# A change to a kernel

A Trainium2 kernel in raw Bass. Each change is traced through the code before it is run; then its result is given, and at the end why.

## The inputs

From the reference program:

~~~python
D_MODEL = 1024
BATCH = 1
SEQ = 256
DEPTH = 1
DEC_BATCH = 8
DEC_SEQ = 1
PAST_LEN = 2048
PAGE_SIZE = 128
N_MEM = 256
SSM_HEADS = 16
SSM_HEAD_DIM = 64
SSM_INNER = SSM_HEADS * SSM_HEAD_DIM
SSM_STATE = 128
SSM_GROUPS = 4
SSM_CONV = 4
SSM_CONV_DIM = SSM_INNER + 2 * SSM_GROUPS * SSM_STATE
SSD_CHUNK = 128
SC_WIDTH = D_MODEL
SC_CONV = 3
IN_PROJ_DIM = SSM_INNER + SSM_CONV_DIM + SSM_HEADS + 3 * SC_WIDTH + 2 * D_MODEL
XA_HEADS = 4
XA_HEAD_DIM = D_MODEL // XA_HEADS
N_EXPERTS = 32
TOP_K = 4
D_FF = D_MODEL
SWIGLU_LIMIT = 7.0
SWIGLU_ALPHA = 1.702
MOE_BLOCK = 128
EPS = 1e-6
kernel_name = 'hybrid_ssd_shortconv_memxattn_moe_step'
~~~

The reference program's inputs, by name, type and shape:

~~~text
x_prompt: float32 [1, 256, 1024]
x_sample: float32 [8, 1, 1024]
mem_prompt: float32 [1, 256, 1024]
state_ssm: float32 [1, 8, 16, 64, 128]
state_mamba_conv: float32 [1, 8, 3, 2048]
state_short_conv: float32 [1, 8, 2, 1024]
cache_mem_k: float32 [1, 8, 256, 4, 256]
cache_mem_v: float32 [1, 8, 256, 4, 256]
norm_mix: float32 [1, 1024]
w_in: float32 [1, 1024, 8208]
w_mconv: float32 [1, 4, 2048]
b_mconv: float32 [1, 2048]
dt_bias: float32 [1, 16]
a_log: float32 [1, 16]
d_skip: float32 [1, 16]
norm_ssm: float32 [1, 1024]
w_sconv: float32 [1, 3, 1024]
w_out: float32 [1, 1024, 1024]
norm_xattn: float32 [1, 1024]
norm_mem: float32 [1, 1024]
w_xq: float32 [1, 1024, 1024]
w_xk: float32 [1, 1024, 1024]
w_xv: float32 [1, 1024, 1024]
w_xo: float32 [1, 1024, 1024]
norm_moe: float32 [1, 1024]
w_router: float32 [1, 1024, 32]
b_router: float32 [1, 32]
w_gate_up: float32 [1, 32, 1024, 2048]
b_gate_up: float32 [1, 32, 2048]
w_down: float32 [1, 32, 1024, 1024]
b_down: float32 [1, 32, 1024]
norm_final: float32 [1024]
~~~

## The kernel

This version passes the check below. Parts that the changes do not touch are left out, as marked.

~~~python
from contextlib import ExitStack
import concourse.bass as bass
from concourse import mybir
F32 = mybir.dt.float32
I32 = mybir.dt.int32
ALU = mybir.AluOpType
ACT = mybir.ActivationFunctionType
AX = mybir.AxisListType
P = 128
D = 1024
KB = D // P
TP, TS = 256, 8
T = TP + TS
TILES = [(0, 128), (128, 128), (256, 8)]
TILES_P = [(0, 128), (1, 128)]
H, HD, NST, G = 16, 64, 128, 4
CONV = 2048
XB = CONV // P
NM, XH = 256, 4
E, CAP, LIMIT, ALPHA = 32, 64, 7.0, 1.702
PAIRS, MAXP = E // 2, -(-T // CAP)
SLOTS, CW = 4, 512
EPS = 1e-6
A_, D_ = "act", "dve"
PLAN = [("xT", 8, A_), ("par0", 1, A_), ("rbc", 1, D_), ("xb", 4, A_), ("memT", 2, A_),
        ("xb", 1, A_), ("memT", 2, A_), ("xb", 1, A_), ("dt", 1, D_), ("par1", 1, A_), ("xb", 2, A_),
        ("mbc", 1, D_), ("xb", 1, A_), ("mst", 1, A_), ("xb", 1, A_), ("sst", 1, A_), ("xb", 1, A_), ("dtt", 1, D_),
        ("xb", 3, A_), ("acum", 1, D_), ("xb", 2, A_)]
PLAN += [("cc", 4, A_), ("cv", 2, D_), ("xs0", 1, D_), ("cv", 1, D_), ("xs0", 1, D_), ("cv", 1, D_),
         ("btok0", 1, A_), ("cc", 1, A_), ("xs1", 1, D_), ("cc", 1, A_), ("xs1", 1, D_), ("cc", 1, A_),
         ("btok1", 1, A_), ("cc", 1, A_), ("cv", 4, D_)]
def ssd_step(n):
    jobs = [("sc", 1, D_)] if n < 2 * G else []
    return jobs + ([("y", 1, D_)] if n >= 2 else [])
STEP_AT = {("cb", 2): 0, ("cb", 3): 1, ("cb", 5): 2, ("cb", 7): 3, ("z", 0): 4, ("z", 2): 5, ("z", 3): 6,
           ("z", 5): 7, ("z", 6): 8, ("z", 7): 9}
for _j in range(8):
    PLAN += [("cb", 1, D_)]
    if _j < 2:
        PLAN += [("sin", 1, A_)]
    PLAN += ssd_step(STEP_AT["cb", _j]) if ("cb", _j) in STEP_AT else []
for _j in range(8):
    PLAN += [("z", 1, A_)]
    PLAN += ssd_step(STEP_AT["z", _j]) if ("z", _j) in STEP_AT else []
PLAN += [("fin", 2, A_), ("dec", 1, D_), ("brow", 2, A_)]
for _j in range(4):
    PLAN += [("ga", 2, A_), ("kp", 1, A_)]
for _j in range(8):
    PLAN += [("gb", 1, A_)]
    if _j >= 4:
        PLAN += [("gn", 1, A_)]
PLAN += [("kT", 4, A_), ("vp", 2, A_), ("wo", 8, D_), ("q", 2, D_), ("h1ss", 1, A_), ("q", 3, D_), ("qr", 1, A_), ("att", 1, A_),
         ("qb", 2, D_), ("q", 1, D_), ("att", 1, A_), ("qb", 2, D_), ("q", 1, D_), ("qb", 2, D_), ("q", 1, D_),
         ("qb", 2, D_), ("pT", 2, A_), ("qr", 1, A_), ("att", 2, A_), ("qb", 2, D_), ("o", 1, A_), ("qb", 2, D_), ("vp", 1, A_),
         ("qb", 2, D_), ("o", 1, A_), ("qb", 2, D_), ("vp", 1, A_), ("sT", 1, D_), ("pT", 2, A_), ("o", 2, A_),
# ... lines 56 to 63 stand in the diff
        JOB[_n, _seen.get(_n, 0)] = len(WHO)
        NAMES.append((_n, _seen.get(_n, 0)))
        _seen[_n] = _seen.get(_n, 0) + 1
        BANK.append(_banks[0][_i % len(_banks[0])] if _banks else len(WHO) % 8)
        PREV.append(_last.get(BANK[-1]))
        _last[BANK[-1]] = len(WHO)
# ... lines 70 to 86 left out
def build(nc, a, outs):
    with ExitStack() as ctx:
        def sb(name, shape, dt=F32):
            return ctx.enter_context(nc.sbuf_tensor(name, shape, dt))
        def sem(name):
            return ctx.enter_context(nc.semaphore(name))
        bank = [ctx.enter_context(nc.psum_tensor(f"bank{i}", [P, 512], F32)) for i in range(8)]
        ring = sb("ring", [P, SLOTS, 8, CW])
        wide = sb("wide", [P, 64 * T + KB * NM])
        projT = wide[:, 0:64 * T].rearrange("p (a b) -> p a b", b=T)
# ... lines 97 to 101 left out
        gmoe = sb("gmoe", [P, 4, 2])
        id4 = sb("id4", [P, E])
# ... lines 104 to 107 left out
        ident, ones, uinc, ustr = (sb(n, [P, P]) for n in ("ident", "ones", "uinc", "ustr"))
# ... lines 109 to 117 left out
        small = sb("small", [P, 320])
        rinv = sb("rinv", [P, T])
# ... lines 120 to 125 left out
        kept_x = kept[:, 0:176].rearrange("p (b n) -> p b n", b=XB)
        kept_cv = kept[:, 176:256].rearrange("p (b n) -> p b n", b=KB)
        R0, Z, GA, SCC, SCV, SCB, GB = 0, 16, 24, 32, 40, 48, 56
# ... lines 129 to 137 left out
        mstate = projT[0:24, GB:GB + 8, 0:256]
        sstate = projT[0:16, GA:GA + 4, 0:256]
        r0 = region(R0, 16)
# ... lines 141 to 147 left out
        gbr = region(GB, 8)
# ... lines 149 to 152 left out
        yT = projT[:, SCB:SCB + 8, :]
        u = projT[:, SCV:SCV + 8, :]
# ... lines 155 to 162 left out
        gbs = projT[:, GB:GB + 8, :]
# ... lines 164 to 167 left out
        qT = projT[:, Z:Z + 8, :]
        oT = projT[:, GA:GA + 8, :]
        pr = region(SCC, 8)[:, 0:2048].rearrange("p (t h m) -> p t h m", t=2, h=4)
        pT = region(SCV, 8)[:, 0:2048].rearrange("p (h m t) -> p h m t", h=4, m=2)
        sqh = projT[:, GB:GB + 8, :]
        junk = gbr[:, 0:256]
        scs = gbr[:, 256:320]
        sPT = gbr[:, 320:384].rearrange("p (m c) -> p m c", m=2)
# ... lines 176 to 182 stand in the diff
            at[0] += n
            return moe[:, at[0] - n:at[0]]
        xtok = cut(3 * D).rearrange("p (t n) -> p t n", t=3)
        acc = cut(3 * D).rearrange("p (t n) -> p t n", t=3)
        selT = cut(3 * P).rearrange("p (t n) -> p t n", t=3)
        selG = cut(3 * P).rearrange("p (t n) -> p t n", t=3)
        xg = cut(KB * P).rearrange("p (k n) -> p k n", k=KB)
        gT = cut(T)
        onehot = cut(2 * P).rearrange("p (u n) -> p u n", u=2)
        mrows, srows = [xtok[64:75, 2, :], xtok[96:107, 2, :]], moe[0:10, at[0] + 4096:at[0] + 5120]
        first_acts = moe[:, at[0]:at[0] + 4096]
        gate, up, sig = (cut(D).rearrange("p (h n) -> p h n", h=2) for _ in range(3))
        actT = cut(KB * P).rearrange("p (k n) -> p k n", k=KB)
        ytok = cut(D)
        rkp = cut(3 * (MAXP + 1) * E).rearrange("p (t n) -> p t n", t=3)
        gts = cut(3 * E).rearrange("p (t n) -> p t n", t=3)
        lg = cut(3 * E).rearrange("p (t n) -> p t n", t=3)
        msk = cut(3 * E).rearrange("p (t n) -> p t n", t=3)
        eqm = cut(3 * E).rearrange("p (t n) -> p t n", t=3)
        cum = cut(3 * E).rearrange("p (t n) -> p t n", t=3)
        zer = cut(E)
# ... lines 204 to 209 stand in the diff
        MW, MB_, SW, NSSM, NMIX, NXA, NMEM, NMOE, NFIN = 0, 64, 80, 104, 112, 120, 128, 136, 144
        bank_filled, act_emptied, dve_emptied = sem("bank_filled"), sem("act_emptied"), sem("dve_emptied")
        act_step, dve_step, pool_step = sem("act_step"), sem("dve_step"), sem("pool_step")
        slot_full = [sem(f"slot_full{i}") for i in range(6)]
        moe_full = [sem(f"moe_full{i}") for i in range(9)]
# ... lines 215 to 222 left out
        names = ("consts_set", "ones_set", "x_summed", "x_root", "x_rms", "x_normed", "mem_summed", "mem_root", "mem_rms",
                 "mem_normed", "dsk_in", "dt_abs", "dt_exp", "dt_one", "dt_log", "a_exp", "dt_ready", "convolved", "conv_silu",
                 "cv_ready", "u_ready", "acum_read", "decay_out", "decay_used", "dw_exp", "xdte_ready", "seg_ready", "dcy_ready", "m_ready",
                 "ce_ready", "dec_ready", "state_new", "state_read", "z_silu", "gated", "u_squared",
                 "a_ready", "merged_ready", "h_squared", "h1_summed", "xn_ready",
                 "att_max", "probs_ready", "s_exp", "s_probs",
# ... lines 229 to 235 stand in the diff
        def filled(eng, name, k=0):
            i = JOB[name, k]
            eng.wait_ge(bank_filled, i + 1)
            return bank[BANK[i]]
        def emptied(eng, name, k=0):
            i = JOB[name, k]
            eng.wait_ge(act_emptied if WHO[i] == A_ else dve_emptied, emptied_before(i + 1, WHO[i]))
        def free_bank(pe, name, k=0):
            i = JOB[name, k]
            if PREV[i] is not None:
                w = WHO[PREV[i]]
                pe.wait_ge(act_emptied if w == A_ else dve_emptied, emptied_before(PREV[i] + 1, w))
            return bank[BANK[i]]
# ... lines 249 to 254 left out
        mslot += [x.rearrange("p (k n) -> p k n", k=8) for x in (
            first_acts, tokT[:].rearrange("p s a b -> p (s a b)")[:, 0:4096], wide[:, GB * T:GB * T + 4096])]
# ... lines 257 to 282 left out
        for name, _, i, _ in WEIGHTS:
# ... lines 284 to 318 left out
        def _(sp):
# ... lines 320 to 322 left out
            def early(i):
# ... lines 324 to 340 left out
                if i == 4:
                    sp.dma_start(gmoe[:], a["norm_moe"][0].rearrange("(s p m) -> p s m", p=P, m=2)).then_inc(S["bias_in"], 16)
                    for q in range(4):
                        sp.dma_start(bgu[32 * q:32 * q + 32, :], a["b_gate_up"][0][:, q * CW:q * CW + CW])\
                            .then_inc(S["bias_in"], 16)
                    sp.dma_start(brt[:], a["b_router"][0].partition_broadcast(P)).then_inc(S["bias_in"], 16)
                    sp.dma_start(wrt[:], a["w_router"][0].rearrange("(k p) n -> p k n", p=P)).then_inc(S["bias_in"], 16)
                    sp.dma_start(gfin[:], a["norm_final"].partition_broadcast(P)).then_inc(S["gfin_in"], 16)
            for i, (name, src, where, free) in enumerate(WEIGHTS):
# ... lines 350 to 370 left out
            def first_chunk(j):
                i = FIRST_SLOT[j]
                sp.dma_start(chunk_view(i, j), moe_chunk(0, j)).then_inc(moe_full[i], 16)
            filled(sp, "so", 0)
            for q in range(4):
                sp.dma_start(bgu_crossed[32 * q:32 * q + 32, :], a["b_gate_up"][0][:, (q ^ 1) * CW:(q ^ 1) * CW + CW])\
# ... lines 377 to 387 stand in the diff
                i, j = RING[(g - AHEAD) % 8], g % 12
                sp.dma_start(chunk_view(i, j), moe_chunk(pair, j)).then_inc(moe_full[i], 16)
            for g, done_stages in zip(range(AHEAD, AHEAD + 8), (1, 2, 3, 5, 6, 7, 8, 9)):
                sp.wait_ge(S["stage_done"], done_stages)
# ... lines 392 to 394 left out
            with sp.Fori(0, n * (PAIRS // 2) + (PAIRS // 2 - 1)) as it:
                for g in range(17, 41):
                    sp.wait_ge(S["stage_done"], it * 24 + (g - 7))
                    refill(g, (it * 2 + g // 12) % PAIRS)
            for g in range(12 * PAIRS - 7, 12 * PAIRS):
                sp.wait_ge(S["stage_done"], n * (12 * PAIRS) + (g - 7))
# ... lines 401 to 406 left out
            sp.dma_start(outs[0][0, 0:P, :], acc[:, 0, :]).then_inc(S["y_out"], 16)
            for h in range(2):
                sp.wait_ge(S["y_ready"], 2 + h)
                sp.dma_start(outs[0][0, P:2 * P, 512 * h:512 * h + 512], acc[:, 1, 512 * h:512 * h + 512])\
                    .then_inc(S["y_out"], 16)
            sp.wait_ge(S["y_ready"], 4)
            sp.dma_start(outs[1].rearrange("b s n -> (b s) n"), acc[0:TS, 2, :]).then_inc(S["y_out"], 16)
            sp.wait_ge(S["y_out"], 64)
        @block.gpsimd
        def _(pool):
            st = Steps(pool, pool_step)
            pool.memset(ones[:], 1.0).then_inc(S["ones_set"], 1)
            for m in (ident, uinc, ustr):
# ... lines 420 to 422 left out
            for m, op in ((uinc, ALU.is_ge), (ustr, ALU.is_gt)):
                st(pool.affine_select(out=m[:], in_=m[:], compare_op=op, fill=0.0, base=0,
                                      pattern=[[1, P]], channel_multiplier=-1))
            pool.iota(iota[:], pattern=[[1, CAP]], base=1, channel_multiplier=0,
# ... lines 427 to 463 left out
            pool.dma_start(outs[6][0, 0].rearrange("(m p) h d -> p m (h d)", p=P), vtok).then_inc(S["v_out"], 16)
            pool.wait_ge(S["k_out"], 16)
            pool.wait_ge(S["v_out"], 16)
# ... lines 467 to 469 left out
            for i in range(2):
                cols = slice(1024 * i, 1024 * i + 1024)
                pool.dma_start(outs[3][0, 0][:, cols], mrows[i][0:3, :]).then_inc(S["mrows_out"], 16)
                pool.dma_start(outs[8][0, :, 2, cols], mrows[i][3:11, :]).then_inc(S["mrows_out"], 16)
# ... lines 474 to 480 left out
        def _(s):
            st, done = Steps(s, act_step), InOrder(act_emptied, A_)
            def copy(out, in_, scale=1.0):
                return s.activation(out, in_, ACT.Copy, scale=scale)
# ... lines 485 to 496 left out
            def root(acc, col, n, sem_):
# ... lines 498 to 517 left out
            s.activation(alog[:], alog[:], ACT.Exp).then_inc(S["a_exp"], 1)
            s.wait_ge(S["dt_abs"], 1)
            s.activation(dw[:, 1], dw[:, 1], ACT.Exp, scale=-1.0).then_inc(S["dt_exp"], 1)
# ... lines 521 to 534 left out
            copy(kept_x, projT[:, R0:R0 + XB, T - 11:T]).then_inc(S["raw_kept"], 1)
# ... lines 536 to 542 left out
            s.activation(small[:, 64:112], small[:, 64:112], ACT.Exp).then_inc(S["dw_exp"], 1)
# ... lines 544 to 584 left out
            s.activation(dec, dec, ACT.Exp).then_inc(S["dec_ready"], 1)
# ... lines 586 to 588 left out
            s.activation(projT[:, Z:Z + 8, :], projT[:, Z:Z + 8, :], ACT.Silu).then_inc(S["z_silu"], 1)
# ... lines 590 to 616 left out
            for k in range(KB):
                emptied(s, "wo", k)
                copy(xnT[:, k, :], hT[:, k, :], pcol(NXA + k)).then_inc(S["xn_ready"], 1)
# ... lines 620 to 654 left out
            s.activation(sP, sP, ACT.Exp, bias=small[0:32, 32:33], accum_out=small[0:32, 33:34]).then_inc(S["s_exp"], 1)
# ... lines 656 to 658 left out
            def copy_so(i):
                move("so", i, stok[:, i // 2, i % 2 * 512:i % 2 * 512 + 512], 512)
            def copy_sx(i):
                b = filled(s, "sx", i)
                for j in range(2):
                    h = 2 * (i % 2) + j
                    ins = copy(oT[:, 2 * h:2 * h + 2, TP + i // 2 * 4:TP + i // 2 * 4 + 4],
# ... lines 666 to 669 left out
                done(ins, "sx", i)
# ... lines 671 to 678 left out
            s.activation(small[:, 300:301], eps[:], ACT.Sqrt)
            def raw_tokens(h):
                for t, n in TILES_P:
                    move("xtok", 3 * h + t, acc[0:n, t, 512 * h:512 * h + 512], 512, n)
                if h == 0:
# ... lines 684 to 689 stand in the diff
                if k < KB - 1:
                    copy(xnT[:, k, :], hT[:, k, :], pcol(NMOE + k)).then_inc(S["hg_ready"], 1)
                if k == 4:
                    raw_tokens(0)
            b = filled(s, "rs")
            s.wait_ge(S["rr_one"], 1)
            s.activation(rr[:, 0:2], b[:, 0:2], ACT.Sqrt, bias=eps[:, 0:1], scale=1.0 / D).then_inc(S["rr_root"], 1)
# ... lines 697 to 714 stand in the diff
                    copy(xgt[:, 512 * h:512 * h + 512], bank[4 + h][:, :]).then_inc(S["xgt_ready"], 1)
            def experts(at, first=False, final=False):
                def sigmoid(e):
                    s.wait_ge(S["g_ready"], at(2, e + 1))
                    s.activation(sig[:, e, :], gate[:, e, :], ACT.Sigmoid, scale=ALPHA).then_inc(S["sig_ready"], 1)
                def copy_turned(e):
                    s.wait_ge(S["turned"], at(2, e + 1))
                    copy(actT[:, 4 * e:4 * e + 4, :], bank[2 * e][:, :].rearrange("p (k n) -> p k n", k=4))\
                        .then_inc(S["actT_ready"], 1)
                def copy_y(e):
                    s.wait_ge(S["stage_done"], at(12, 10 + 2 * e))
                    for q in range(1 if final and e else 2):
                        copy(ytok[64 * e:64 * e + 64, 512 * q:512 * q + 512], bank[6 + e][64 * q:64 * q + 64, :])\
# ... lines 728 to 734 left out
                if first:
# ... lines 736 to 738 left out
            experts(first_pair, first=True)
# ... lines 740 to 745 left out
            s.activation(small[:, 301:302], eps[:], ACT.Sqrt)
            for i, t in enumerate((0, 1, 2)):
                n = TILES[t][1]
                s.wait_ge(S["tile_done"], i + 1)
                st(s.activation(xtok[0:n, t, :], acc[0:n, t, :], ACT.Square, accum_out=rfin[0:n, t:t + 1]))
# ... lines 751 to 753 left out
        def _(v):
            st, done = Steps(v, dve_step), InOrder(dve_emptied, D_)
            def bc(x, n):
                return x.unsqueeze(2).to_broadcast([x.shape[0], x.shape[1], n])
# ... lines 758 to 882 left out
            v.wait_ge(S["raw_kept"], 1)
# ... lines 884 to 899 left out
            v.tensor_copy(kept_cv, cv[:, :, T - 10:T]).then_inc(S["cv_kept"], 1)
# ... lines 901 to 913 left out
            def ssd_step(n):
# ... lines 915 to 940 left out
                if n >= 2:
                    c, g = divmod(n - 2, G)
                    cols = slice(c * P, c * P + P)
# ... lines 944 to 965 left out
            for i in range(TS):
# ... lines 967 to 970 left out
                rows = [bcr[i % 2][:, j].unsqueeze(2).to_broadcast([P, G, 2, P]) for j in range(2)]
# ... lines 972 to 974 left out
                v.tensor_tensor(out=by_group(prod), in0=rows[1], in1=by_group(s_), op=ALU.mult).then_inc(S["state_read"], 1)
# ... lines 976 to 1022 left out
            def probabilities(hh):
                for t in range(2):
# ... lines 1025 to 1028 left out
                    v.tensor_tensor(out=p, in0=p, in1=bc(r, 256), op=ALU.mult).then_inc(S["probs_ready"], 1)
            def sample_scores(n):
# ... lines 1031 to 1041 left out
                done(ins, "qb", n)
# ... lines 1043 to 1064 left out
            for n in range(10, 16):
                sample_scores(n)
            b = filled(v, "sT")
            st(v.tensor_reduce(small[0:32, 32:33], b[0:32, 0:256], AX.X, ALU.max, negate=True))
            done(v.tensor_copy(sP, b[0:32, 0:256]), "sT")
# ... lines 1070 to 1081 stand in the diff
            for k in range(KB):
                add_to_h("xo", k)
# ... lines 1084 to 1089 stand in the diff
                        st(ins)
                    else:
                        ins.then_inc(S["sq_summed"], 1)
                if k == 5:
                    router_scratch()
            v.wait_ge(S["rr_root"], 1)
            emptied(v, "rs")
            v.reciprocal(rr[:, 0:3], rr[:, 0:3]).then_inc(S["rr_ready"], 1)
            v.wait_ge(S["rr_ready"], 1)
            for t, (_, n) in enumerate(TILES):
                b = filled(v, "rt", t)
                done(v.scalar_tensor_tensor(out=lg[0:n, t], in0=b[0:n, 0:E], scalar=rr[0:n, t:t + 1],
                                            in1=brt[0:n, :], op0=ALU.mult, op1=ALU.add), "rt", t)
            emptied(v, "rt", 2)
# ... lines 1104 to 1106 left out
            fourth = top[:, :, 3:4].to_broadcast([P, 3, E])
            v.tensor_tensor(out=eqm, in0=lg, in1=fourth, op=ALU.is_equal)
            st(v.tensor_tensor(out=msk, in0=lg, in1=fourth, op=ALU.is_gt))
            st(v.tensor_reduce(need[:, 0:3], msk, AX.X, ALU.add))
# ... lines 1111 to 1114 left out
            st(v.tensor_tensor(out=cum, in0=cum, in1=bc(need[:, 0:3], E), op=ALU.is_le))
            st(v.tensor_tensor(out=eqm, in0=eqm, in1=cum, op=ALU.mult))
            v.tensor_tensor(out=msk, in0=msk, in1=eqm, op=ALU.add).then_inc(S["mask_ready"], 1)
            v.wait_ge(S["mask_ready"], 1)
            def slots_of(x):
                return x.rearrange("p t (j c) -> p t j c", j=2)
            ranks = iota[:].unsqueeze(1).unsqueeze(1).to_broadcast([P, 3, 2, CAP])
            def ranked(dst, e0):
                return v.tensor_tensor(out=slots_of(dst), in0=ranks, op=ALU.is_equal,
                                       in1=rkp[:, :, bass.ds(e0, 2)].unsqueeze(3).to_broadcast([P, 3, 2, CAP]))
            def select(e0):
                ranked(selT, e0).then_inc(S["sel_ready"], 1)
            b = filled(v, "rank")
            for t, (_, n) in enumerate(TILES):
                ins = v.scalar_tensor_tensor(out=rkp[0:n, t, 0:E], in0=b[0:n, t * E:t * E + E], scalar=1.0,
                                             in1=msk[0:n, t], op0=ALU.add, op1=ALU.mult)
            ins = v.scalar_tensor_tensor(out=rkp[32:32 + TS, 2, 0:E], in0=b[0:TS, 2 * E:3 * E], scalar=1.0,
                                         in1=msk[0:TS, 2], op0=ALU.add, op1=ALU.mult)
            done(ins, "rank")
            emptied(v, "rank")
            v.wait_ge(S["consts_set"], 2)
# ... lines 1136 to 1154 stand in the diff
            st(v.tensor_scalar(small[0:1, 1:2], small[0:1, 0:1], float(CAP), None, ALU.is_gt))
            for p in range(2, MAXP):
                st(v.scalar_tensor_tensor(out=small[0:1, 1:2], in0=small[0:1, 0:1], scalar=float(CAP * p),
                                          in1=small[0:1, 1:2], op0=ALU.is_gt, op1=ALU.add))
            v.tensor_copy(npass[0:1, 0:1], small[0:1, 1:2]).then_inc(S["passes_ready"], 1)
# ... lines 1160 to 1173 stand in the diff
                if j == 0:
                    for h in range(2):
                        rows = slice(32 * h, 32 * h + TS)
                        ins = v.tensor_tensor(out=acc[0:TS, 2, 512 * h:512 * h + 512] if last else acc[rows, 2, 0:512],
                                              in0=bank[5 if last else 6][rows, :], in1=acc[rows, 2, 0:512], op=ALU.add)
                    return ins.then_inc(S["scat_read"], 1)
                t, h = order[j]
                dst = acc[:, t, 512 * h:512 * h + 512]
                return v.tensor_tensor(out=dst, in0=bank[j - 1 if last else 6 + j % 2][:, :], in1=dst, op=ALU.add)\
                    .then_inc(S["scat_read"], 1)
            def experts(at, pair, after, buf, first=False, final=False):
                if not final:
                    if not first:
                        v.wait_ge(S["xy_full"], at(2, 0))
                    select(at(2, 2))
                if not first:
                    v.wait_ge(S["gt_full"], at(1, 0))
                st(ranked(selG, at(2, 0)))
                v.tensor_tensor(out=slots_of(selG), in0=slots_of(selG), op=ALU.mult,
                                in1=gts[:, :, bass.ds(pair * 2, 2)].unsqueeze(3).to_broadcast([P, 3, 2, CAP]))\
                    .then_inc(S["selg_ready"], 1)
                if not final:
                    v.wait_ge(S["stage_done"], at(12, 1))
                    mark(after, 1 - buf)
                for e in range(2):
                    v.wait_ge(S["stage_done"], at(12, 4 + 4 * e))
                    v.tensor_scalar(gate[:, e, :], bank[2 * e][:, :], LIMIT, None, ALU.min).then_inc(S["g_ready"], 1)
                    st(v.tensor_scalar(up[:, e, :], bank[2 * e + 1][:, :], LIMIT, -LIMIT, ALU.min, ALU.max))
# ... lines 1202 to 1207 left out
                    if e == 0 and not first:
# ... lines 1209 to 1213 left out
                v.tensor_copy(gT, bank[4][:, 0:T]).then_inc(S["gT_ready"], 1)
# ... lines 1215 to 1223 left out
            v.wait_ge(S["stage_done"], last_pair(n)(12, 12))
            v.tensor_copy(ytok[64:128, 512:1024], bank[7][64:128, :]).then_inc(S["ytok_ready"], 1)
# ... lines 1226 to 1233 left out
            for i in range(3):
                for j in ((1, 2), (3, 4), (0,))[i]:
                    accumulate(beyond(n), j, True)
                v.wait_ge(S["scat_read"], beyond(n)(5, (-3, -1, 0)[i]))
                v.memset(small[:, 310 + i:311 + i], 0.0).then_inc(S["tile_done"], 1)
# ... lines 1239 to 1242 left out
        def _(pe):
            last = [None]
            def mm(out, lhsT, rhs, start=True, stop=True):
                last[0] = pe.matmul(out, lhsT, rhs, start=start, stop=stop)
                return last[0]
            in_order = InOrder(bank_filled)
            def close(name, k=0):
                in_order(last[0], name, k)
# ... lines 1251 to 1398 left out
            def ssd_step(n):
                if n < 2 * G:
                    c, g = divmod(n, G)
                    cols = slice(c * P, c * P + P)
# ... lines 1403 to 1573 left out
            b = free_bank(pe, "sP")
# ... lines 1575 to 1577 left out
            close("sP")
            emptied(pe, "sP")
            def weigh_caches(i):
                grp, hh = divmod(i, 2)
                vals = [cache_in(pe, f"V{2 * grp + j}") for j in range(2)]
                b = free_bank(pe, "so", i)
                for m in range(2):
                    for x in range(4):
                        mm(b[32 * x:32 * x + 32, :], sPT[:, m, :], vals[x // 2][:, x % 2, m, hh * 512:hh * 512 + 512],
                           m == 0, m == 1)
                close("so", i)
            def turn_values(i):
                emptied(pe, "so", i)
                b = free_bank(pe, "sx", i)
# ... lines 1592 to 1594 left out
                close("sx", i)
# ... lines 1596 to 1604 left out
            def route(k):
                if k < KB - 1:
                    pe.wait_ge(S["hg_ready"], k + 1)
                else:
                    pe.wait_ge(S["hg_last"], 1)
                for t, (c, n) in enumerate(TILES):
                    if k == 0:
                        free_bank(pe, "rt", t)
# ... lines 1613 to 1625 stand in the diff
                for t, (c, n) in enumerate(TILES):
                    j = 3 * (k // 4) + t
                    if k % 4 == 0:
                        free_bank(pe, "xtok", j)
                    b = bank[BANK[JOB["xtok", j]]]
                    turn(b[0:n, k % 4 * P:k % 4 * P + P], hT[:, k, c:c + n])
                    if k % 4 == 3:
                        close("xtok", j)
            def cache_rows(name, k, src, n):
                b = free_bank(pe, name, k)
                for i in range(4):
                    turn(b[0:n, i * P:i * P + P], src[:, 4 * k + i, :])
                close(name, k)
            def stay_warm(times):
                for _ in range(times):
                    pe.matmul(bank[4][:, 0:256], ident[:], bgu[:, 0:256], start=True, stop=True)
# ... lines 1642 to 1676 stand in the diff
                pe.wait_ge(S["sel_ready"], count)
                for h in range(2):
                    rows = slice(32 * h, 32 * h + TS)
                    mm(bank[4 + h][:, :], selT[rows, 2, :], xtok[rows, 2, 0:512], True, False)
                for h in range(2):
                    for t in range(2):
                        mm(bank[4 + h][:, :], selT[:, t, :], xtok[:, t, 512 * h:512 * h + 512], False, t == 1)
                    last[0].then_inc(S["xy_full"], 1)
            def turn_rows(count):
                for h in range(2):
                    pe.wait_ge(S["xgt_ready"], count + h)
                    for i in range(4):
                        src = xgt[:, 512 * h:512 * h + 512].rearrange("p (s d m) -> p s m d", d=P, m=2)
                        turn(bank[4 + h][:, i * P:i * P + P], src[:, i // 2, i % 2, :])
                    last[0].then_inc(S["xgt_turned"], 1)
            def scatter(at):
                pe.wait_ge(S["ytok_ready"], at(4, 0))
                pe.wait_ge(S["gT_ready"], at(1, 0))
                for h in range(2):
                    mm(bank[6][32 * h:32 * h + TS, :], gT[:, TP:T], ytok[:, 512 * h:512 * h + 512])
                last[0].then_inc(S["scat_full"], 1)
                for j in range(1, 5):
                    t, h = (j - 1) // 2, (j - 1) % 2
                    if j > 1:
                        pe.wait_ge(S["scat_read"], at(5, j - 6))
                    mm(bank[6 + j % 2][:, :], gT[:, t * P:t * P + P], ytok[:, 512 * h:512 * h + 512])
                    last[0].then_inc(S["scat_full"], 1)
            def last_scatter(at):
                pe.wait_ge(S["ytok_ready"], at(4, 0))
                pe.wait_ge(S["gT_ready"], at(1, 0))
                for t in range(2):
                    for h in range(2):
                        mm(bank[2 * t + h][:, :], gT[:, t * P:t * P + P], ytok[:, 512 * h:512 * h + 512])
                        last[0].then_inc(S["scat_full"], 1)
                for h in range(2):
                    mm(bank[5][32 * h:32 * h + TS, :], gT[:, TP:T], ytok[:, 512 * h:512 * h + 512])
                last[0].then_inc(S["scat_full"], 1)
            def hidden_bias(at, buf):
                pe.wait_ge(S["onehot_ready"], at(1, 1))
                for e in range(2):
                    for b in range(2):
                        for h in range(2):
                            rows = 32 * (2 * b + (h ^ e))
                            mm(bank[2 * e + b][64 * h:64 * h + 64, :], onehot[rows:rows + 32, buf, 64 * e:64 * e + 64],
                               (bgu, bgu_crossed)[e][rows:rows + 32, :], True, False)
            def output_bias(buf):
                for e in range(2):
                    rows = slice(64 + 32 * e, 96 + 32 * e)
# ... lines 1725 to 1745 stand in the diff
                    i = RING[(g - AHEAD) % 8] if g >= AHEAD else FIRST_SLOT[j]
                    fill = 16 * ((g - AHEAD) // 8 + 2)
                    if g < AHEAD:
                        pe.wait_ge(moe_full[i], 16)
                    elif final:
# ... lines 1751 to 1754 left out
                def gate_up(e, part):
                    w = landed(4 * e + part)
                    for m in range(2):
                        k = 2 * part + m
                        for b in range(2):
                            for h in range(2):
                                mm(bank[2 * e + b][64 * h:64 * h + 64, :], xg[:, k, 64 * e:64 * e + 64],
                                   w[:, m, (2 * b + h) * CW:(2 * b + h + 1) * CW], False, k == KB - 1)
                    last[0].then_inc(S["stage_done"], 1)
                def turn_acts(e):
                    pe.wait_ge(S["act_ready"], at(2, e + 1))
                    for i in range(4):
                        turn(bank[2 * e][:, i * P:i * P + P], neighbours(up[:, e, :], 4)[:, 0, i, :])
                    last[0].then_inc(S["turned"], 1)
                def down(e):
                    pe.wait_ge(S["actT_ready"], at(2, e + 1))
                    for part in range(2):
                        w = landed(8 + 2 * e + part)
                        for m in range(4):
                            if final and e == 1 and part == 1 and m == 2:
                                pe.wait_ge(last_half, 16)
                            for q in range(2):
                                mm(bank[6 + e][64 * q:64 * q + 64, :], actT[:, 4 * e + m, 64 * part:64 * part + 64],
                                   w[:, m, q * CW:q * CW + CW], False, part == 1 and m == 3)
# ... lines 1779 to 1791 stand in the diff
                turn_acts(0)
                if not first:
                    scatter(at)
                gate_up(1, 2)
                gate_up(1, 3)
                if not first:
                    pe.wait_ge(S["scat_read"], at(5, 0))
                if final:
                    output_bias(buf)
                    down(0)
                    turn_acts(1)
                else:
# ... lines 1804 to 1809 stand in the diff
                pe.wait_ge(S["selg_ready"], at(1, 1))
                for t, (c, r) in enumerate(TILES):
                    turn(bank[4][:, c:c + r], selG[0:r, t, :])
                last[0].then_inc(S["gt_full"], 1)
                down(1)
            experts(first_pair, 0, 0, first=True)
# ... lines 1816 to 1828 left out
def kernel(**inputs):
# ... lines 1830 to 1839 left out
    outs = [nc.dram_tensor(f"out_{i}", shape, _mybir.dt.float32, kind="ExternalOutput").ap()
            for i, shape in enumerate(_OUTS)]
# ... lines 1842 to 1844 left out
~~~

## The check

Each version is built for the chip and then run in the instruction-level simulator with its race detector on. The run must end, and the outputs must be finite and agree with the reference within bounds. A version can fail by a data race, a semaphore race, a deadlock, NaN or inf, wrong values, a read of memory that it has not written, or a refusal by the build. The simulator fills memory that was never written with NaN and refuses most reads of bytes that still belong to an earlier tile.

## Change 1, to the kernel above

~~~diff
--- before.py
+++ after.py
@@ -56,8 +56,8 @@
          ("sP", 1, A_), ("so", 2, A_), ("sx", 1, A_), ("so", 1, A_), ("sx", 1, A_), ("so", 1, A_), ("sx", 2, A_),
          ]
 PLAN += [("xo", 5, D_, (0, 1)), ("xtok", 3, A_, (3, 4, 5)), ("xo", 3, D_, (1, 0)),
-         ("rs", 1, A_, (1,)), ("rt", 3, D_, (2, 6, 7)), ("xtok", 3, A_, (3, 4, 5)), ("mrow", 4, A_, (0, 1, 6, 7)),
-         ("srow", 2, A_, (0, 3)), ("rank", 1, D_, (2,)), ("total", 1, D_, (5,))]
+         ("rs", 1, A_, (0,)), ("rt", 3, D_, (2, 6, 7)), ("xtok", 3, A_, (3, 4, 5)), ("rank", 1, D_, (6,)),
+         ("total", 1, D_, (7,)), ("mrow", 4, A_, (6, 7)), ("srow", 2, A_, (6, 7))]
 JOB, WHO, NAMES, BANK, PREV, _seen, _last = {}, [], [], [], [], {}, {}
 for _n, _k, _w, *_banks in PLAN:
     for _i in range(_k):
@@ -176,7 +176,7 @@
         sP = gbr[0:32, 384:640]
         qrows = gbr[:, 640:1664]
         stok = region(SCB, 8)[:, 0:2048].rearrange("p (g n) -> p g n", g=2)
-        sqo = projT[:, GB:GB + 8, :]
+        sqo = projT[:, R0:R0 + 8, :]
         moe = projT[:, 0:GB, :].rearrange("p a b -> p (a b)")
         at = [0]
         def cut(n):
@@ -204,6 +204,7 @@
         top = cut(24).rearrange("p (t n) -> p t n", t=3)
         need = cut(8)
         rr, rfin = cut(4), cut(4)
+        units = cut(9)
         assert at[0] <= GB * T
         def pcol(i):
             return par[:, i // P, i % P:i % P + 1]
@@ -229,7 +230,7 @@
                  "lg_ready", "lg_exp", "mask_ready", "rr_one", "passes_ready", "hg_ready", "hg_last", "sq_summed", "raw_kept", "cv_kept", "rr_ready",
                  "rr_root", "xtok_ready", "gfin_in", "bias_in", "crossed_in",
                  "mrows_out", "srows_out", "rows_kept", "k_out", "v_out", "fin_out", "y_out", "copy_out",
-                 "stage_done", "xy_full", "xgt_ready", "xgt_turned", "xg_ready", "scat_full", "scat_read", "turned",
+                 "stage_done", "xy_full", "xg_gathered", "xg_quarter", "xgt_ready", "xgt_turned", "xg_ready", "scat_full", "scat_read", "turned",
                  "gt_full", "g_ready", "sig_ready", "act_ready", "actT_ready", "ytok_ready", "gT_ready",
                  "gates_ready", "sel_ready", "selg_ready", "onehot_ready", "tile_done", "f_rms", "y_ready")
         S = {n: sem(n) for n in names}
@@ -377,11 +378,9 @@
                     .then_inc(S["crossed_in"], 16)
             for e in range(2):
                 sp.dma_start(acc[64 + 32 * e:96 + 32 * e, 2, :], a["b_down"][0]).then_inc(S["crossed_in"], 16)
-            for j, name, k in ((2, "so", 1), (4, "so", 1), (5, "so", 3), (0, "so", 3), (6, "so", 3), (1, "xo", 3), (3, "xo", 7)):
+            for j, name, k in ((2, "so", 1), (4, "so", 1), (5, "so", 3), (0, "so", 3), (6, "so", 3), (8, "so", 3), (1, "xo", 3), (3, "xo", 7)):
                 filled(sp, name, k)
                 first_chunk(FIRST_SLOT.index(j))
-            filled(sp, "rs")
-            first_chunk(8)
             filled(sp, "xtok", 5)
             first_chunk(7)
             def refill(g, pair):
@@ -684,6 +683,7 @@
                     move("xtok", 2, acc[0:TS, 2, 0:512], 512, TS)
                 else:
                     copy(acc[32:32 + TS, 2, 0:512], filled(s, "xtok", 5)[0:TS, 0:512])
+            s.wait_ge(S["v_out"], 16)
             for k in range(KB):
                 emptied(s, "xo", k)
                 s.activation(sqo[:, k, :], hT[:, k, :], ACT.Square).then_inc(S["h_squared"], 1)
@@ -697,18 +697,19 @@
             done(s.activation(rr[0:TS, 2:3], b[0:TS, 2:3], ACT.Sqrt, bias=eps[0:TS, 0:1], scale=1.0 / D), "rs")
             raw_tokens(1)
             emptied(s, "xtok", 4)
-            s.wait_ge(S["v_out"], 16)
             s.wait_ge(S["rr_ready"], 1)
             done(copy(xtok[32:32 + TS, 2, 0:512], filled(s, "xtok", 5)[0:TS, 0:512], rr[0:TS, 2:3]), "xtok", 5)
             copy(xtok[0:TS, 2, 0:512], acc[0:TS, 2, 0:512], rr[0:TS, 2:3]).then_inc(S["xtok_ready"], 1)
-            for t, n in TILES_P:
-                copy(xtok[0:n, t, :], acc[0:n, t, :], rr[0:n, t:t + 1]).then_inc(S["xtok_ready"], 1)
+            for h in range(2):
+                for t, n in TILES_P:
+                    cols = slice(512 * h, 512 * h + 512)
+                    copy(xtok[0:n, t, cols], acc[0:n, t, cols], rr[0:n, t:t + 1]).then_inc(S["xtok_ready"], 1)
+            s.wait_ge(S["lg_ready"], 1)
+            s.activation(gts, gts, ACT.Exp).then_inc(S["lg_exp"], 1)
             for k in range(4):
                 move("mrow", k, mrows[k // 2][:, k % 2 * 512:k % 2 * 512 + 512], 512, 11)
             for k in range(2):
                 move("srow", k, srows[:, 512 * k:512 * k + 512], 512, 10)
-            s.wait_ge(S["lg_ready"], 1)
-            s.activation(gts, gts, ACT.Exp).then_inc(S["lg_exp"], 1)
             def copy_rows(count):
                 for h in range(2):
                     s.wait_ge(S["xy_full"], count + h)
@@ -1070,12 +1071,17 @@
             v.wait_ge(S["s_exp"], 1)
             st(v.reciprocal(small[0:32, 33:34], small[0:32, 33:34]))
             v.tensor_scalar(sP, sP, small[0:32, 33:34], None, ALU.mult).then_inc(S["s_probs"], 1)
+            def mark(pair, buf):
+                v.tensor_copy(onehot[:, buf].rearrange("p (j c) -> p j c", j=2), bc(id4[:, bass.ds(pair * 2, 2)], CAP))\
+                    .then_inc(S["onehot_ready"], 1)
             def router_scratch():
                 v.wait_ge(S["v_out"], 16)
                 v.wait_ge(S["fin_out"], 16)
                 v.wait_ge(S["bias_in"], 112)
                 st(v.memset(eqm, 0.0))
                 st(v.memset(zer, 0.0))
+                st(v.memset(units, 0.0))
+                st(v.memset(units[:, 0:9:4], 1.0))
                 st(v.memset(rkp, 0.0))
                 st(v.memset(lg, 0.0))
                 v.memset(rr, 1.0).then_inc(S["rr_one"], 1)
@@ -1084,6 +1090,8 @@
                 if k == KB - 1:
                     emptied(v, "xo", k)
                     v.tensor_scalar(xnT[:, k, :], hT[:, k, :], pcol(NMOE + k), None, ALU.mult).then_inc(S["hg_last"], 1)
+                    filled(v, "xo", k)
+                    mark(0, 0)
                 elif k:
                     ins = add_square(k, sqo, 8)
                     if k < KB - 2:
@@ -1136,19 +1144,21 @@
             select(0)
             v.tensor_tensor(out=gts, in0=lg, in1=top[:, :, 0:1].to_broadcast([P, 3, E]), op=ALU.subtract)\
                 .then_inc(S["lg_ready"], 1)
-            b = filled(v, "total")
-            done(v.tensor_reduce(small[0:1, 0:1], b[0:1, 0:E], AX.X, ALU.max), "total")
-            def mark(pair, buf):
-                v.tensor_copy(onehot[:, buf].rearrange("p (j c) -> p j c", j=2), bc(id4[:, bass.ds(pair * 2, 2)], CAP))\
-                    .then_inc(S["onehot_ready"], 1)
-            mark(0, 0)
+            gains = gmoe[:].rearrange("p s m -> p (s m)")
             def spread_half(n, h):
                 v.wait_ge(S["xgt_turned"], n + (h + 1))
                 v.tensor_tensor(out=xg[:, 4 * h:4 * h + 4, :], in0=bank[4 + h][:, :].rearrange("p (k n) -> p k n", k=4),
-                                in1=bc(gmoe[:].rearrange("p s m -> p (s m)")[:, 4 * h:4 * h + 4], P), op=ALU.mult)\
-                    .then_inc(S["xg_ready"], 1)
-            v.wait_ge(S["bias_in"], 112)
-            spread_half(0, 0)
+                                in1=bc(gains[:, 4 * h:4 * h + 4], P), op=ALU.mult).then_inc(S["xg_ready"], 1)
+            for q in range(2):
+                v.wait_ge(S["xg_gathered"], q + 1)
+                v.tensor_tensor(out=xg[:, 2 * q:2 * q + 2, :],
+                                in0=bank[4][:, 256 * q:256 * q + 256].rearrange("p (k n) -> p k n", k=2),
+                                in1=bc(gains[:, 2 * q:2 * q + 2], P), op=ALU.mult).then_inc(S["xg_quarter"], 1)
+            v.wait_ge(S["xgt_turned"], 2)
+            v.tensor_tensor(out=xg[:, 4:8, :], in0=bank[5][:, :].rearrange("p (k n) -> p k n", k=4),
+                            in1=bc(gains[:, 4:8], P), op=ALU.mult).then_inc(S["xg_ready"], 2)
+            b = filled(v, "total")
+            done(v.tensor_reduce(small[0:1, 0:1], b[0:1, 0:E], AX.X, ALU.max), "total")
             for p in range(1, MAXP + 1):
                 st(v.tensor_scalar(rkp[:, :, p * E:p * E + E], rkp[:, :, 0:E], float(-CAP * p), None, ALU.add))
             emptied(v, "total")
@@ -1160,14 +1170,13 @@
             def spread(n):
                 for h in range(2):
                     spread_half(n, h)
-            spread_half(0, 1)
             v.wait_ge(S["lg_exp"], 1)
             st(v.tensor_tensor(out=gts, in0=gts, in1=msk, op=ALU.mult))
             st(v.tensor_reduce(need[:, 4:7], gts, AX.X, ALU.add))
             st(v.reciprocal(need[:, 4:7], need[:, 4:7]))
             v.tensor_tensor(out=gts, in0=gts, in1=bc(need[:, 4:7], E), op=ALU.mult).then_inc(S["gates_ready"], 1)
             v.wait_ge(S["gates_ready"], 1)
-            v.wait_ge(S["xtok_ready"], 3)
+            v.wait_ge(S["xtok_ready"], 5)
             n0, order = st.n, [None, (0, 0), (0, 1), (1, 0), (1, 1)]
             def accumulate(at, j, last=False):
                 v.wait_ge(S["scat_full"], at(5, (j - 1) % 5 - 4 if last else j - 4))
@@ -1613,13 +1622,17 @@
                     mm(bank[BANK[JOB["rt", t]]][0:n, 0:E], xnT[:, k, c:c + n], wrt[:, k, :], k == 0, k == KB - 1)
                     if k == KB - 1:
                         close("rt", t)
-            def sum_tokens():
+            def sum_early():
                 b = free_bank(pe, "rs")
                 pe.wait_ge(S["sq_summed"], 1)
+                for t, (c, n) in enumerate(TILES):
+                    mm(b[0:n, 0:3], rinv[:, c:c + n], units[:, 3 * t:3 * t + 3], t == 0, False)
+            def sum_last():
                 pe.wait_ge(S["h_squared"], 16)
-                for t, (c, n) in enumerate(TILES):
-                    mm(b[0:n, t:t + 1], rinv[:, c:c + n], ones[:, 0:1], True, False)
-                    mm(b[0:n, t:t + 1], sqo[:, KB - 1, c:c + n], ones[:, 0:1], False, True)
+                b = bank[BANK[JOB["rs", 0]]]
+                for t in (2, 0, 1):
+                    c, n = TILES[t]
+                    mm(b[0:n, 0:3], sqo[:, KB - 1, c:c + n], units[:, 3 * t:3 * t + 3], False, t == 1)
                 close("rs")
             def turn_tokens(k):
                 emptied(pe, "xo", k)
@@ -1642,35 +1655,16 @@
             pe.wait_ge(S["bias_in"], 112)
             for j in range(KB):
                 project("xo", (j,), "xo", oT)
+                if j == KB - 1:
+                    sum_early()
                 if j:
                     route(j - 1)
-                    turn_tokens(j - 1)
-            sum_tokens()
+                    if j < KB - 1:
+                        turn_tokens(j - 1)
+            sum_last()
             route(KB - 1)
+            turn_tokens(KB - 2)
             turn_tokens(KB - 1)
-            pe.wait_ge(S["raw_kept"], 1)
-            cache_rows("mrow", 0, kept_x, 11)
-            cache_rows("mrow", 1, kept_x, 11)
-            cache_rows("mrow", 2, kept_x, 11)
-            cache_rows("mrow", 3, kept_x, 11)
-            pe.wait_ge(S["cv_kept"], 1)
-            cache_rows("srow", 0, kept_cv, 10)
-            cache_rows("srow", 1, kept_cv, 10)
-            emptied(pe, "xtok", 5)
-            stay_warm(2)
-            pe.wait_ge(S["mask_ready"], 1)
-            b = free_bank(pe, "rank")
-            for t, (_, n) in enumerate(TILES):
-                for u in range(t):
-                    mm(b[0:n, t * E:t * E + E], ones[:, 0:n], msk[:, u], u == 0, False)
-                mm(b[0:n, t * E:t * E + E], ustr[0:n, 0:n], msk[0:n, t], t == 0, True)
-            close("rank")
-            b = free_bank(pe, "total")
-            for t, (_, n) in enumerate(TILES):
-                mm(b[:, 0:E], ones[0:n, :], msk[0:n, t], t == 0, t == 2)
-            close("total")
-            emptied(pe, "rank")
-            pe.wait_ge(S["xtok_ready"], 3)
             def neighbours(x, m):
                 return x.rearrange("t (s d m) -> t s m d", d=P, m=m)
             def gather(count):
@@ -1725,21 +1719,36 @@
                     for q in range(2):
                         mm(bank[6 + e][64 * q:64 * q + 64, :], onehot[rows, buf, 64 * e:64 * e + 64],
                            acc[rows, 2, q * CW:q * CW + CW], True, False)
-            def gather_turned(h):
-                for i in range(4):
+            def gather_turned(h, blocks):
+                for i in blocks:
                     for t in (0, 1):
                         rows = xtok[:, t, 512 * h:512 * h + 512].rearrange("p (s d m) -> p s m d", d=P, m=2)
                         mm(bank[4 + h][:, i * P:i * P + P], rows[:, i // 2, i % 2, :], selT[:, t, :], t == 0, False)
                     rows = slice(32 * h, 32 * h + TS)
                     ends = xtok[rows, 2, 0:512].rearrange("p (s d m) -> p s m d", d=P, m=2)
                     mm(bank[4 + h][:, i * P:i * P + P], ends[:, i // 2, i % 2, :], selT[rows, 2, :], False, True)
-                last[0].then_inc(S["xgt_turned"], 1)
-            pe.wait_ge(S["sel_ready"], 1)
-            gather_turned(0)
-            emptied(pe, "srow", 1)
+            for name, k in (("xo", 6), ("rs", 0), ("rt", 0), ("xtok", 3)):
+                emptied(pe, name, k)
             pe.wait_ge(S["crossed_in"], 96)
             hidden_bias(first_pair, 0)
-            emptied(pe, "total")
+            emptied(pe, "xtok", 4)
+            stay_warm(4)
+            pe.wait_ge(S["mask_ready"], 1)
+            b = free_bank(pe, "rank")
+            for t, (_, n) in enumerate(TILES):
+                for u in range(t):
+                    mm(b[0:n, t * E:t * E + E], ones[:, 0:n], msk[:, u], u == 0, False)
+                mm(b[0:n, t * E:t * E + E], ustr[0:n, 0:n], msk[0:n, t], t == 0, True)
+            close("rank")
+            b = free_bank(pe, "total")
+            for t, (_, n) in enumerate(TILES):
+                mm(b[:, 0:E], ones[0:n, :], msk[0:n, t], t == 0, t == 2)
+            close("total")
+            stay_warm(1)
+            pe.wait_ge(S["sel_ready"], 1)
+            pe.wait_ge(S["xtok_ready"], 3)
+            gather_turned(0, (0, 1))
+            last[0].then_inc(S["xg_gathered"], 1)
             def experts(at, pair, buf, it=None, first=False, final=False):
                 def landed(j):
                     g = 12 * pair + j
@@ -1779,13 +1788,32 @@
                         last[0].then_inc(S["stage_done"], 1)
                 if not first:
                     hidden_bias(at, buf)
-                pe.wait_ge(S["xg_ready"], at(2, 1))
-                gate_up(0, 0)
                 if first:
-                    gather_turned(1)
-                gate_up(0, 1)
+                    gather_turned(0, (2, 3))
+                    last[0].then_inc(S["xg_gathered"], 1)
+                    pe.wait_ge(S["xg_quarter"], 1)
+                    gate_up(0, 0)
+                    emptied(pe, "xtok", 5)
+                    pe.wait_ge(S["xtok_ready"], 5)
+                    gather_turned(1, range(4))
+                    last[0].then_inc(S["xgt_turned"], 2)
+                    pe.wait_ge(S["xg_quarter"], 2)
+                    gate_up(0, 1)
+                    pe.wait_ge(S["raw_kept"], 1)
+                    cache_rows("mrow", 0, kept_x, 11)
+                    cache_rows("mrow", 1, kept_x, 11)
+                else:
+                    pe.wait_ge(S["xg_ready"], at(2, 1))
+                    gate_up(0, 0)
+                    gate_up(0, 1)
                 pe.wait_ge(S["xg_ready"], at(2, 2))
                 gate_up(0, 2)
+                if first:
+                    cache_rows("mrow", 2, kept_x, 11)
+                    cache_rows("mrow", 3, kept_x, 11)
+                    pe.wait_ge(S["cv_kept"], 1)
+                    cache_rows("srow", 0, kept_cv, 10)
+                    cache_rows("srow", 1, kept_cv, 10)
                 gate_up(0, 3)
                 gate_up(1, 0)
                 gate_up(1, 1)
@@ -1804,6 +1832,8 @@
                     gather(at(1, 2))
                     turn_acts(1)
                     turn_rows(at(2, 1))
+                    if first:
+                        emptied(pe, "srow", 1)
                     output_bias(buf)
                     down(0)
                     pe.wait_ge(S["xg_ready"], at(2, 3))
~~~

### Trace

1. Hunks in order.
- PLAN: `rs` bank 1→0; `rank` 2→6, `total` 5→7, both now before `mrow`/`srow`, which use banks 6, 7.
- `sqo` moves from blocks GB.. to R0.. of `projT`.
- New `units = cut(9)`; new semaphores `xg_gathered`, `xg_quarter`.
- SP: slot 8 loads after `so` 3 instead of after `rs`.
- ACT: `v_out` wait moves ahead of the squares; `xtok` copies split in halves (`xtok_ready` total 5); Exp moves ahead of the `mrow`/`srow` moves.
- DVE: `mark(0, 0)` earlier; `units` memsets; `xg` spread in quarters; `total` read later.
- PE: `sum_early`/`sum_last`; `hidden_bias` earlier; `cache_rows` inside the first `experts`; `gather_turned` split.

2. The new place of `sqo`, in floats of `moe`. T = 264, so `sqo` covers 0..2111. `xtok` is the first cut, 0..3071. Thus `sqo` lies in `xtok[:, 0, :]`, `xtok[:, 1, :]` and the first 64 columns of `xtok[:, 2, :]`. `sqo[:, 7]` is 1848..2111. `acc` starts at 3072 and is not touched. `mrows` in `xtok[64:75, 2, :]` overlap 2048..2111 but are written after the `xtok` copies.
Do the `xtok` writes wait for the readers of `sqo`? ACT does `s.wait_ge(S["rr_ready"], 1)` first. `rr_ready` follows `emptied(v, "rs")`, which follows `close("rs")` in `sum_last`, the last PE reader. DVE `add_square` precedes `sq_summed`, which `sum_early` waits for. ACT's own squares are ordered through `h_squared` 16. Closed.
Do the squares wait for earlier users of R0? `s.wait_ge(S["v_out"], 16)` is now before them. The definitions of `vtok` and other R0 aliases are left out.

3. Slot 8 earlier. `mslot` ends with `wide[:, GB * T:GB * T + 4096]`, blocks 56 to about 71.5. With `sqo` gone, the users of blocks 56 to 63 after `sqh` are `sPT`, `sP`, `qrows`, `scs`, `junk`. `sPT` is last read by the matmuls closed by `close("so", 3)`; `sP` and `qrows` precede `sP` → `so`. `filled(sp, "so", 3)` covers them. The call `first_chunk(FIRST_SLOT.index(8))` replaces `first_chunk(8)`; `FIRST_SLOT` is left out. Users of the tail `KB * NM` area are also left out.

4. `units`. Memset 0 over 9, then 1.0 at 0, 4, 8. `units[:, 0:3]` = (1,0,0), `[3:6]` = (0,1,0), `[6:9]` = (0,0,1). It is written in `router_scratch` at k == 5; `sq_summed` is incremented at k == 6, after the `st` steps. `sum_early` waits `sq_summed` 1 before reading. Nine floats more; the assert total involves `xgt`, not printed, growth is small.

5. The `rs` accumulation in bank 0. `sum_early`: t=0 `start=True` on 128 partitions, columns 0:3, writes (s0,0,0). t=1 adds (0,s1,0). t=2 on partitions 0:8 adds (0,0,s2). `sum_last` adds t=2, 0, 1 with stop on the last. The Trainium skill, PSUM — Partial Sum Buffer, states that a first matmul clears the bits of the bank on the quadrants it writes and sets them on its columns; later ones add. One start per bank, so the sums are right. Does anything else write bank 0 in between? `xo` banks: 0,1,0,1,0 then 1,0,1. `xo` 6 is bank 0 and PREV of `rs`; `free_bank` waits for it. Between the two halves only `route(6)` runs, on banks 2, 6, 7. ACT reads `b[:, 0:2]` and `b[0:TS, 2:3]`, all written.

6. Job order for `InOrder`. PE closes: xo 0–4, xtok 0–2 (j=4, `turn_tokens(3)`), xo 5–7, rs, rt 0–2, xtok 3–5, rank, total, mrow 0–3, srow 0–1. This matches PLAN. `turn_tokens(4)` at j=5 waits for xtok 0–2 emptied by `raw_tokens(0)` at ACT k == 4, which needs only xo 4. `sum_early` at j=7 waits on DVE k=6, needing xo 6. No cycle.

7. `mark(0, 0)` earlier. `onehot` sits at 3072·2+384·2+1024+264 = 8200..8455, blocks 31.06 to 32.03, inside `oT` (24..31) and the start of `pr`. `filled(v, "xo", 7)` orders it after the last PE reader of `oT`. `id4` is computed by DVE's `tensor_reduce`, not loaded by a DMA; `bias_in` 112 is already waited at k == 5.

8. `hidden_bias` on banks 0–3. Last users: bank 0 `rs`, bank 1 `xo` 7, bank 2 `rt` 0, bank 3 `xtok` 3. The list waits `xo` 6, not 7; does bank 1 race? `emptied(pe, "rt", 0)` counts DVE jobs up to `rt` 0, which include `xo` 7, and `turn_tokens(7)` already did `emptied(pe, "xo", 7)`. `rank`, `total`, `mrow`, `srow` no longer use banks 0–3, so the open groups survive. `crossed_in` 96 and `onehot_ready` 1 are waited.

9. Bank 4 in quarters. PE: `stay_warm` after `emptied(pe, "xtok", 4)`; `gather_turned(0, (0, 1))` writes columns 0:256 and increments `xg_gathered` to 1. Then `experts(first=True)` begins with `gather_turned(0, (2, 3))`, columns 256:512, with no wait between; `pe.wait_ge(S["xg_quarter"], 1)` comes after it. DVE q=0: `wait_ge(xg_gathered, 1)`, then reads `bank[4][:, 0:256]`. Is that read ordered against the PE write of columns 256:512? The read follows only increment 1; the write precedes only increment 2. Nothing orders them. Both span all 128 partitions of bank 4. The same skill page states that two engines on one bank and quadrant at once collide, also on disjoint columns, and that PSUM must be guarded by bank, not address. The old code read bank 4 only after all four blocks (`xgt_turned`). This is an unordered same-bank pair on every schedule.

10. Remaining semaphores. `xtok_ready`: 1 for tile 2, 2–3 for half 0, 4–5 for half 1. PE waits 3 for half 0, 5 for half 1. Rows 32:40 of tile 2 are covered by `emptied(pe, "xtok", 5)`. `xgt_turned` gets one +2, DVE waits 2; `xg_ready` one +2, PE waits `at(2, 2)`; totals equal the old 1+1. `xg_gathered` 1, 2 and `xg_quarter` 1, 2 come from one engine each.

11. Cycles in the first pair. `mrow` 0 takes bank 6 after `rank`; `mrow` 1 takes bank 7 after `total`, which DVE reads after `xgt_turned` 2, issued earlier on PE. ACT waits `lg_ready`, issued after `select(0)`, before the quarters. ACT's `mrow` moves precede later expert work. `output_bias` on banks 6, 7 waits `emptied(pe, "srow", 1)`. `srows` aliases `ytok` (offset +4096); its waits are left out. No cycle appears in the printed lines.

12. Weighing. Steps 5 to 8, 10 and 11 close. Step 9 leaves the DVE read of bank 4 columns 0:256 unordered against PE writes to columns 256:512 of the same bank, on every schedule. The bytes are disjoint, so the failure depends on the detector working per bank. Earlier possible faults, the R0 aliases of `sqo` and the slot 8 load, rest on omitted lines and are only possible. The forecast is a data race in the form of a PSUM bank conflict on bank 4.

Verdict before the run: it fails with a data race (chance of passing: 20 in 100).

### Result

The version failed with a data race.

~~~text
PsumBankConflict: PSUM bank conflict (core 0): DVE READ(bank4) and the earlier PE WRITE(bank4) both use PSUM bank 4, partitions 0-31, and nothing orders them: the earlier instruction is PE instruction #1244 and engine DVE is only synchronized with PE instructions through #1238.
Prior Instruction I-4263 :  PE Matmult out=[dt.float32@bank4_set+384:[[512, 128], [1, 128]]] in=[dt.float32@wide_set+6400:[[18944, 8], [1, 128]], dt.float32@wide_set+2305:[[18944, 8], [2, 128]]] start_tensor_calc=False stop_tensor_calc=True tile_size=(32, 128) tile_position=(0, 0)  update:S[xg_gathered]++1
Current Instruction I-2126 : DVE TensorTensor wait:S[xg_gathered]>=1 out=[dt.float32@wide_set+6912:[[18944, 128], [1, 256]]] in=[dt.float32@bank4_set:[[512, 128], [1, 256]], dt.float32@gmoe_set:[[8, 128], [1, 2], [0, 128]]] op=AluOpType.mult  update:S[xg_quarter]++1
~~~

## Trying a fix

Step 9 found this fault. PE #1244 is block 3 of `gather_turned(0, (2, 3))`, at `bank4_set+384`; DVE's I-2126 is the q=0 read, synchronized only through #1238, six matmuls earlier. The existing `xg_quarter` wait must precede those six.

~~~diff
--- before.py
+++ after.py
@@ -1790,7 +1790,7 @@
                     hidden_bias(at, buf)
                 if first:
+                    pe.wait_ge(S["xg_quarter"], 1)
                     gather_turned(0, (2, 3))
                     last[0].then_inc(S["xg_gathered"], 1)
-                    pe.wait_ge(S["xg_quarter"], 1)
                     gate_up(0, 0)
                     emptied(pe, "xtok", 5)
~~~

PE now writes columns 256:512 only after DVE's first quarter read completes, and the second read follows `xg_gathered` 2, after which PE leaves bank 4 alone until past `xg_quarter` 2. No cycle arises: the first quarter needs only `xg_gathered` 1, issued earlier. Counts and space stay unchanged. The remaining risk is a hidden fault in the moved `mrow`/`srow` jobs or in aliases resting on left-out lines; the printed orders favour a pass. Chance of passing: 77 in 100.

The patched version passed the check.

The pass confirms that the reorder closes the bank 4 conflict; it was not run on a chip. The patch cures the fault and gives up only the overlap of blocks 2 and 3 with DVE's first read. The fix's "must precede those six" is too strong: a separate bank for blocks 2 and 3 would also keep the engines apart. So would the DVE side: if both quarter reads waited for `xg_gathered` 2, neither would start before PE has written all of bank 4. The latter was not run.

## Why change 1 failed

The rule comes from the Trainium skill, PSUM — Partial Sum Buffer: two engines that access one bank and quadrant at the same time collide even on disjoint columns, so PSUM is guarded by bank and quadrant, not by address. In the original kernel `spread_half` waited for `xgt_turned`, raised after all four blocks.

A run on a chip would go wrong whenever the two accesses overlap in time (not run): that page reports status 1004 and mostly wrong data for the colliding read.

The trace in hindsight. Step 9 decided it. Step 4 was wrong that the assert's total involves `xgt`: every `cut` before the assert is printed, and they sum to 14704 floats, 14713 with `units`, against a limit of 14784. Steps 2, 3 and 11 rested partly on left-out lines: the R0 aliases of `sqo`, `FIRST_SLOT`, the waits for `srows`. The patched version keeps the `sqo` placement, the slot 8 load, the early `mark(0, 0)`, `units`, the `rs` accumulation, and `mrow` and `srow` on banks 6 and 7. It ran to the end, so the check raises no objection to them; this settles nothing about a chip.

To carry over. When a read of a PSUM bank is split so that it starts after part of the bank is filled, check whether another engine can still access that bank on the same quadrants during the read, at whatever columns. If so, put the parts in different banks, or add a wait that orders the read against those accesses, before or after them.
